# A change to a kernel

A Trainium2 kernel in raw Bass. Each change is traced through the code before it is run; then its result is given, and at the end why.

## The inputs

From the reference program:

~~~python
D_MODEL = 1024
BATCH = 1
SEQ = 1024
DEPTH = 2
DEC_BATCH = 8
DEC_SEQ = 1
PAST_LEN = 4096
PAGE_SIZE = 128
N_META = 16
N_A_LAYERS = DEPTH // 2
N_B_LAYERS = DEPTH - N_A_LAYERS
HG_HEADS = 8
HG_KDIM = 128
HG_VDIM = D_MODEL // HG_HEADS
HG_FDIM = HG_HEADS * HG_KDIM
HG_CHUNK = 64
LB_FLOOR = 1e-30
MLA_HEADS = 8
KV_LORA = 256
Q_LORA = 384
NOPE_DIM = 128
ROPE_DIM = 64
V_DIM = 128
ROPE_THETA = 10000.0
ATTN_SCALE = (NOPE_DIM + ROPE_DIM) ** -0.5
Q_BLOCK = 128
MASK_VALUE = -1e30
D_FF = 4 * D_MODEL
EPS = 1e-6
kernel_name = "yoco_hgrn2_mla_decoder_step"
~~~

The reference program's inputs, by name, type and shape:

~~~text
x_prompt: float32 [1, 1024, 1024]
x_sample: float32 [8, 1, 1024]
state_hgrn: float32 [1, 8, 8, 128, 128]
cache_ckv: float32 [320, 128, 256]
cache_krope: float32 [320, 128, 64]
page_table: int32 [8, 32]
meta_tokens: float32 [16, 1024]
norm_mix: float32 [2, 1024]
norm_mlp: float32 [2, 1024]
norm_final: float32 [1024]
hg_wq: float32 [1, 1024, 1024]
hg_wf: float32 [1, 1024, 1024]
hg_wi: float32 [1, 1024, 1024]
hg_wg: float32 [1, 1024, 1024]
hg_gnorm: float32 [1, 1024]
hg_wo: float32 [1, 1024, 1024]
hg_lower_bounds: float32 [1, 1024]
norm_kv: float32 [1024]
w_dkv: float32 [1024, 256]
kv_norm: float32 [256]
w_kr: float32 [1024, 64]
w_uk: float32 [256, 8, 128]
w_uv: float32 [256, 8, 128]
w_dq: float32 [1, 1024, 384]
q_norm: float32 [1, 384]
w_uq: float32 [1, 384, 8, 192]
w_o: float32 [1, 1024, 1024]
w_up: float32 [2, 1024, 4096]
w_down: float32 [2, 4096, 1024]
~~~

## The kernel

This version passes the check below. Parts that the changes do not touch are left out, as marked.

~~~python
from contextlib import ExitStack
import numpy as np
import concourse.bass as bass
from concourse import mybir
F32 = mybir.dt.float32
F32R = mybir.dt.float32r
I32 = mybir.dt.int32
ALU = mybir.AluOpType
ACT = mybir.ActivationFunctionType
AX = mybir.AxisListType
P = 128
D = 1024
# ... lines 13 to 20 left out
FULL = PROMPT // P
# ... lines 22 to 119 left out
def split_blocks(k, pool, count, widths=(WB, WB), first=0):
    nc, n0, per = k.nc, k.n_w + first, len(widths)
    assert n0 % 2 == 0 and per % 2 == 0 and count % per == 0
    with pool.Fori(0, count // per) as i:
        for j, width in enumerate(widths):
# ... lines 125 to 127 left out
            raw, high, low = (w[:, slot, 0:width] for w in (k.w_raw, k.w_hi, k.w_lo))
            nc.gpsimd.tensor_copy(high, raw).then_inc(k.w_hi_done, 1)
            pool.wait_ge(k.w_hi_done, n + 1)
            nc.gpsimd.tensor_tensor(low, raw, high, ALU.subtract).then_inc(k.w_split, 1)
def split_block(k, pool, n, width):
    nc, slot = k.nc, n % 2
    raw, high, low = (w[:, slot, 0:width] for w in (k.w_raw, k.w_hi, k.w_lo))
    pool.wait_ge(k.w_loaded[slot], (n // 2 + 1) * 16)
    pool.wait_ge(k.w_used, n + 1)
    nc.gpsimd.tensor_copy(high, raw).then_inc(k.w_hi_done, 1)
    pool.wait_ge(k.w_hi_done, n + 1)
    nc.gpsimd.tensor_tensor(low, raw, high, ALU.subtract).then_inc(k.w_split, 1)
def split_scaled(k, pool, n, width, gain, count):
    nc, slot = k.nc, n % 2
    raw, high, low = (w[:, slot, 0:KD * width] for w in (k.w_raw, k.w_hi, k.w_lo))
# ... lines 143 to 147 left out
    nc.gpsimd.tensor_copy(high, raw).then_inc(k.w_hi_done, 1)
    pool.wait_ge(k.w_hi_done, n + 1)
    nc.gpsimd.tensor_tensor(low, raw, high, ALU.subtract).then_inc(k.w_split, 1)
# ... lines 151 to 220 left out
def load_tokens(k):
# ... lines 222 to 224 left out
    with ExitStack() as mem:
# ... lines 226 to 229 left out
        first, last, consts, ident_in, filled = (k.sem(n) for n in (
            "x_first", "x_last", "consts", "ident_in", "filled"))
# ... lines 232 to 237 left out
        with nc.Block() as block:
# ... lines 239 to 248 left out
            def _(act):
                act.dma_start(k.ident[:, :], dr["ident"]).then_inc(ident_in, 16)
                for dst, src in small:
                    act.dma_start(dst[:, :] if dst.shape != src.shape else dst, src,
                                  allow_slow_non_contiguous=True).then_inc(consts, 16)
# ... lines 254 to 256 left out
                act.wait_ge(consts, 16 * len(small))
# ... lines 258 to 307 left out
UNIT_NAMES = ("v0 v1 i0 i1 v2 i2 i3 i4 i5 half whole0 whole1 k0 k1 k2 kv0 kv1 kv2 one0 one1 "
              "late o0 o1 o2 sums back0 back1 back2").split()
# ... lines 310 to 325 left out
def hgrn(k, w_out):
# ... lines 327 to 335 left out
    with ExitStack() as mem:
# ... lines 337 to 347 left out
        S = sb("S", [P, NT + 1, P])
# ... lines 349 to 361 left out
        consts = sem("consts")
# ... lines 363 to 382 left out
        with nc.Block() as block:
# ... lines 384 to 416 left out
            def _(pe):
# ... lines 418 to 443 left out
                def inner_scores(h, u, lhs, rhs, tail):
# ... lines 445 to 447 left out
                    if tail:
                        makers.append(lambda m: part(m, 0, FULL * SIDE, lhs, FULL * P, rhs, FULL * P, TAIL))
# ... lines 450 to 573 left out
            def _(act):
                for j in range(SIDES):
                    at = slice(j * SIDE, (j + 1) * SIDE)
                    act.dma_start(level_mask[at, :, :], dr["level_mask"][at, 0:INNER, at]).then_inc(consts, 16)
                for dst, src in ((lb[:, :, 0], dr["hg_lower_bounds"][0]), (g_head[:, :], dr["hg_gnorm"][0])):
                    act.dma_start(dst, src.rearrange("(t p) -> p t", p=P),
                                  allow_slow_non_contiguous=True).then_inc(consts, 16)
# ... lines 581 to 693 left out
                def high(head):
                    src = o_head[:, :] if head >= HEADS - 2 else o_back[:, head, :]
                    if head >= HEADS - 2:
                        act.wait_ge(o_ready, head + 1)
                    else:
                        act.wait_ge(back[head], 16)
                    nc.scalar.activation(k.xg_hi[:, head, :], src, ACT.Copy).then_inc(k.hi_ready, 1)
                h = HEADS - 1
                for slot in range(SLOTS):
                    rec(h, slot)
                    if slot == 0:
                        act.wait_ge(k.g_done, g_out0)
                        for head in EARLY_HEADS:
                            high(head)
                    elif slot == 1:
                        evac(h, 3)
                high(h)
                act.wait_ge(s_stored, 32 * HEADS + 32)
            @block.vector
            def _(dve):
# ... lines 714 to 726 left out
                dve.wait_ge(consts, (SIDES + 2) * 16)
# ... lines 728 to 1023 left out
        a_there, a_hi_there, a_ready = (k.sem(f"{n}{layer}") for n in ("a_there", "a_hi_there", "a_ready"))
# ... lines 1025 to 1178 left out
def latents(k, keys):
# ... lines 1180 to 1186 left out
    with ExitStack() as mem:
# ... lines 1188 to 1201 left out
        csq, csq_added, c_root, c_done, c_hi, kr_lin, roped, kr_hi, consts, tok_there = (
            k.sem("c_" + n) for n in ("sq", "added", "root", "done", "hi", "kr_lin", "roped", "kr_hi",
                                      "consts", "tok"))
        c_lin, cleared = k.sem("c_lin"), k.sem("c_cleared")
        with nc.Block() as block:
# ... lines 1207 to 1229 left out
            def _(act):
                act.wait_ge(cleared, 1)
                for at in (0, ROPE):
                    act.dma_start(keys.cos[at:at + ROPE, :], dr["cos"]).then_inc(consts, 16)
                    act.dma_start(keys.sin[at:at + ROPE, :], dr["sin"]).then_inc(consts, 16)
                    act.dma_start(keys.rot[at:at + ROPE, at:at + ROPE], dr["rot"]).then_inc(consts, 16)
                act.dma_start(g_c[:, :], dr["kv_norm"].rearrange("(t p) -> p t", p=P),
                              allow_slow_non_contiguous=True).then_inc(consts, 16)
# ... lines 1238 to 1261 left out
            def _(pe):
# ... lines 1263 to 1284 left out
                pe.wait_ge(consts, 112)
                turn_product(k, pe, (g0 + G_TURN, (g0 + G_TURN) % 2), rot, kr32, kr_lin, 1)
                product(4, G_Q1)
                g, outs, w = g0 + G_Q2, banks(k, (g0 + G_Q2) % 2), w_parts(k, 1, P)
                pe.wait_ge(k.w_split, w0 + 5 + 3)
                pe.wait_ge(k.g_free, g - 1)
                for t in range(KD):
                    last = products(nc, outs, w, x, (t,), KD)
                    if t == KD - 1:
                        last.then_inc(k.g_done, 1)
                    if t == 0:
                        free_block(k, pe, g)
                        pe.wait_ge(c_done, KC)
                        pe.wait_ge(roped, 1)
                    for i in range(2 * t, min(2 * t + 2, NT)):
                        turn_token_tile(i)
            @block.vector
            def _(dve):
                link = Chain(dve, k.dve_chain, k.n_dve)
                def take_query(t):
                    g = g0 + Q_AT[t]
                    dve.wait_ge(k.g_done, g + 1)
                    nc.vector.tensor_tensor(in3(q32[:, t, :]), tile(k, g % 2), in3(k.rstd[:, :]),
                                            ALU.mult).then_inc(k.g_free, 1)
                link(nc.vector.memset(keys.pick[:, :, :], 0.0))
                for c in range(NB):
                    link(nc.vector.memset(keys.pick[c * SIDE:(c + 1) * SIDE, c, :], 1.0 / SIDE))
                norm_dve_root(k, dve, sq[:, 0, :], k.rstd[:, :], nn0)
                for t in range(KC):
                    g = g0 + G_C + t
                    dve.wait_ge(k.g_done, g + 1)
                    nc.vector.tensor_tensor(in3(c32[:, t, :]), tile(k, g % 2), in3(k.rstd[:, :]),
                                            ALU.mult).then_inc(k.g_free, 1)
                    dve.wait_ge(k.g_free, g + 1)
                    dve.sem_inc(c_lin, 1)
                dve.wait_ge(csq, KC)
                link(nc.vector.tensor_tensor(sq[:, 0, :], sq[:, 0, :], sq[:, 1, :], ALU.add))
                dve.sem_inc(csq_added, 1)
                g = g0 + G_R
                dve.wait_ge(k.g_done, g + 1)
                nc.vector.tensor_tensor(in3(kr32[:, :]), tile(k, g % 2, ROPE), in3(k.rstd[0:ROPE, :]),
                                        ALU.mult).then_inc(k.g_free, 1)
                dve.wait_ge(k.g_free, g + 1)
                dve.sem_inc(kr_lin, 1)
                dve.wait_ge(c_root, 1)
                nc.vector.reciprocal(total[:, :], total[:, :]).then_inc(k.g_free, 1)
                dve.wait_ge(k.g_free, g0 + G_CN + 1)
                dve.wait_ge(consts, 112)
                for t in range(KC):
                    nc.vector.scalar_tensor_tensor(out=c32[:, t, :], in0=c32[:, t, :], scalar=g_c[:, t:t + 1],
                                                   in1=total[:, :], op0=ALU.mult,
                                                   op1=ALU.mult).then_inc(c_done, 1)
                take_query(0)
                dve.wait_ge(c_done, KC)
                link(nc.vector.tensor_copy(k.ckv_one[:, :, :], c32[:, :, SEQ:NTOK]))
                g = g0 + G_TURN
                dve.wait_ge(k.g_done, g + 1)
                rope_parts(k, link, dve, kr32[:, :], tile(k, g % 2, ROPE), cos, sin, sq[0:ROPE, 1, :],
                           kr32[:, :])
                nc.vector.tensor_copy(k.kr_one[:, :], kr32[:, SEQ:NTOK]).then_inc(k.g_free, 1)
                dve.sem_inc(roped, 1)
                for t in range(KC):
                    dve.wait_ge(c_hi, t + 1)
                    link(nc.vector.tensor_tensor(keys.c_lo[:, t, :], c32[:, t, :], keys.c_hi[:, t, :],
                                                 ALU.subtract))
                dve.wait_ge(kr_hi, 2)
                link(nc.vector.tensor_tensor(keys.kr_lo[0:ROPE, :], kr32[:, :], keys.kr_hi[0:ROPE, :],
                                             ALU.subtract))
                link(nc.vector.tensor_copy(keys.kr_lo[ROPE:P, :], keys.kr_lo[0:ROPE, :]))
                take_query(1)
                take_query(2)
                dve.wait_ge(k.g_free, g0 + N_G)
                k.n_dve = link.base + link.n
    k.n_w += 6
    k.n_scaled += 6
    k.n_g += N_G
    k.n_m += NT
    k.m_read = [m_read[b] + (NT + 1 - b) // 2 for b in range(2)]
    k.n_norm += 1
    k.n_stored += 96
# ... lines 1365 to 1370 stand in the diff
def between(s):
    h, step = s // FULL, s % FULL
    p = h // 2 + 1
    if h + 1 == HEADS:
        return (), ()
    q, kn = (lambda c: ("q", h + 1, c)), (lambda c: ("k", h + 1, c))
    v, rope, turn = (lambda c: ("v", p, c)), (lambda c: ("rope", p, c)), (lambda c: ("turn", p, c))
    if h % 2 == 0:
        table = (((q(0),), (q(1),)), ((q(2),), (kn(0),)), ((), (kn(1),)), ((v(0),), (v(1),)),
                 ((), ()), ((), ()), ((), (v(2),)), ((), (v(3),)))
        return table[step] if 2 * p < HEADS else tuple(tuple(x for x in side if x[0] != "v") for side in table[step])
    return ((((rope(0),), (rope(1),)), ((rope(2),), (q(0),)), ((turn(0),), (q(1),)), ((turn(1),), (turn(2),)),
             ((q(2),), (kn(0),)), ((kn(1),), ()), ((), ()), ((), ()))[step])
# ... lines 1384 to 1408 stand in the diff
        for a in range(-(-(unit(s)[1] + 1) // 4)):
            turn_at[s, a] = n_turns
            n_turns += 1
        if s % 4 == 0 and s:
            turn_at["o", s // 4 - 1] = n_turns
            n_turns += 1
    turn_at["o", UNITS // 4 - 1] = n_turns
    def turns(s):
        return [(turn_at[s, a // 4], range(a, min(a + 4, unit(s)[1] + 1))) for a in range(0, unit(s)[1] + 1, 4)]
    block_of = {("k", 0): 0, ("v", 0): 1, ("rope", 0): 2, ("q", 0): 3}
    for h in range(1, HEADS):
        block_of["q", h] = 4 + 6 * ((h - 1) // 2) + (0 if h % 2 else 4)
        block_of["k", h] = block_of["q", h] + 1
        if h % 2 and h + 1 < HEADS:
            block_of["v", (h + 1) // 2] = block_of["q", h] + 2
            block_of["rope", (h + 1) // 2] = block_of["q", h] + 3
    n_blocks = len(block_of)
    last_piece = {("q", NB - 1), ("k", 1), ("v", 3), ("rope", NB - 1)}
    cq = {"hi": k.xg_hi, "lo": k.xg_lo}
    ckv = {"hi": keys.c_hi, "lo": keys.c_lo}
    w_of = {"hi": k.w_hi, "lo": k.w_lo}
    qn = [{"hi": k.xg_hi[:, 3 + b, :], "lo": k.xg_lo[:, 3 + b, :]} for b in range(2)]
    kn = [{"hi": k.xg_hi[:, 5 + b, :], "lo": k.xg_lo[:, 5 + b, :]} for b in range(2)]
    qr = [k.xg_hi[:, 7, :], k.xg_lo[:, 7, :]]
    kr = (keys.kr_lo[:, :], keys.kr_hi[:, :])
    flat = k.G[:, :, :, :].rearrange("p a b n -> p (a b) n")
    with ExitStack() as mem:
        def sb(name, shape, dt=F32):
            return mem.enter_context(nc.sbuf_tensor(name, shape, dt))
        assert nc.sbuf_base == keys.end
        v = sb("a_v", [P, 2, FULL, 2 * P])
        prob = sb("prob", [P, 2, SEQ])
        pt = sb("a_pt", [P, FULL, P])
        o_rows = sb("a_o_rows", [P, 4, P])
        o_head = sb("a_o_head", [P, 2, 4 * P])
        cq_sq = nc.alloc_sbuf_tensor_at("a_cq_sq", [P, 2, T], F32, offset=keys.end + CQ_SQ_AT)
        qr32 = sb("a_qr32", [P, T])
        q32 = sb("a_q32", [P, 2, TC])
        turned = sb("a_turned", [P, TC])
        causal = sb("causal", [P, P])
        root_rows = turned[0:NB * SIDE, :]
        top, bottom, total, share = (sb("a_" + n, [P, 4]) for n in ("top", "bottom", "total", "share"))
        def sem(n):
            return k.sem("a_" + n)
        consts, rope_half = sem("consts"), sem("rope_half")
        piece_done, piece_out = sem("piece_done"), sem("piece_out")
        hi_there, low_there, roped = sem("hi_there"), sem("low_there"), sem("roped")
        scored, max_there, exp_there = sem("scored"), sem("max"), sem("exp")
        turn_done, turn_out = sem("turn_done"), sem("turn_out")
        valued, o_there = sem("valued"), sem("o_there")
        summed, rooted, inverted, back, back_out = (sem(n) for n in ("summed", "rooted", "inverted", "back", "back_out"))
        def cq_of(t):
            return keys.q32[:, t, :]
        def cq_gain(t):
            return k.g_q[:, t:t + 1]
        def cq_square(t):
            return cq_sq[:, t % 2, :]
        o_stored = [sem("o_stored0"), sem("o_stored1")]
        def cols(c, n=TC):
            return slice(c * n, (c + 1) * n)
        def slot(s):
            return k.G[:, :, :, :].rearrange("p a b n -> p (a b n)")[:, (s % 2) * 1024:(s % 2 + 1) * 1024]
        def bank(x):
            n = number[x]
            return flat[:, FIRST_BANKS[n] if n < len(FIRST_BANKS) else FILL_BANK, :]
        def before_in_bank(x):
            n = number[x]
            at = list(FIRST_BANKS) + [FILL_BANK] * (len(pieces) - len(FIRST_BANKS))
            return max([j + 1 for j in range(n) if at[j] == at[n]], default=0)
        with nc.Block() as block:
            @block.sync
            def _(sp):
                def load_q(b, h):
                    load_block(k, sp, w0 + b, b % 2, KQ, NOPE,
                               w_uq[:, h, 0:NOPE].rearrange("(t p) n -> p t n", p=P))
                def load_k(b, h):
                    load_block(k, sp, w0 + b, b % 2, KC, P, w_uk[:, h, :].rearrange("(t p) n -> p t n", p=P))
                def load_v(b, p):
                    load_block(k, sp, w0 + b, b % 2, KC, 2 * P,
                               w_uv[:, 2 * p:2 * p + 2, :].rearrange("(t p) o n -> p t (o n)", p=P))
                def load_rope(b, p):
                    sp.wait_ge(k.w_split, w0 + b + 1)
                    dst = k.w_raw[:, b % 2, 0:KQ * P].rearrange("p (t o n) -> p t o n", t=KQ, n=ROPE)
                    for a, there in enumerate((rope_half, k.w_loaded[b % 2])):
                        sp.dma_start(dst[:, :, a, :], w_uq[:, 2 * p + a, NOPE:NOPE + ROPE].rearrange(
                            "(t p) n -> p t n", p=P)).then_inc(there, 16)
                        if a == 0:
                            sp.wait_ge(rope_half, (p + 1) * 16)
                load_rope(2, 0)
                load_q(3, 0)
                for h in range(1, HEADS):
                    if h % 2 == 0:
                        load_rope(block_of["rope", h // 2], h // 2)
                    load_q(block_of["q", h], h)
                    load_k(block_of["k", h], h)
                    if h % 2 and h + 1 < HEADS:
                        load_v(block_of["v", (h + 1) // 2], (h + 1) // 2)
                sp.wait_ge(k.w_split, w0 + n_blocks + 2)
                w_kv = k.w_raw[:, :, :].rearrange("p a n -> p (a n)").rearrange("p (t h n) -> p t h n", t=KC, n=P)
                sp.dma_start(w_kv, w_uk.rearrange("(t p) h n -> p t h n", p=P)).then_inc(k.uk_in, 16)
            @block.gpsimd
            def _(pool):
                for b, width in ((1, KC * 2 * P), (2, KQ * P), (3, KQ * P)):
                    split_block(k, pool, w0 + b, width)
                split_blocks(k, pool, 18, (KQ * P, KC * P, KC * 2 * P, KQ * P, KQ * P, KC * P), first=4)
                split_blocks(k, pool, 2, (KQ * P, KC * P), first=22)
            @block.tensor
            def _(pe):
                def q_piece(x, w_slot):
                    _, h, c = x
                    return products(nc, [bank(x)[:, 0:TC]], w_parts(k, w_slot, P),
                                    lambda part, t, _: cq[part][:, t, cols(c)], range(KQ), KQ)
                def k_piece(x, w_slot):
                    _, h, c = x
                    return products(nc, [bank(x)], w_parts(k, w_slot, P),
                                    lambda part, t, _: ckv[part][:, t, cols(c, KEY_COLS_1)], range(KC), KC)
                def v_piece(x, w_slot):
                    _, p, c = x
                    for a in range(2):
                        j = 2 * c + a
                        last = products(nc, [bank(x)[:, a * 2 * P:(a + 1) * 2 * P]],
                                        lambda part, t: ckv[part][:, t, j * P:(j + 1) * P],
                                        lambda part, t, _: w_of[part][:, w_slot, t * 2 * P:(t + 1) * 2 * P],
                                        range(KC), KC)
                    return last
                def turn_piece(x):
                    _, p, c = x
                    pe.wait_ge(piece_out, number["rope", p, c] + 1)
                    return nc.tensor.matmul(bank(x)[:, 0:TC], keys.rot[:, :], qr32[:, cols(c)], start=True, stop=True)
                def piece(x):
                    pe.wait_ge(piece_out, before_in_bank(x))
                    kind = x[0]
                    if kind == "turn":
                        last = turn_piece(x)
                    else:
                        b = block_of[kind, x[1]]
                        if x[2] == 0:
                            pe.wait_ge(k.w_split, w0 + b + 3)
                        last = {"q": q_piece, "rope": q_piece, "k": k_piece, "v": v_piece}[kind](x, b % 2)
                    last.then_inc(piece_done, 1)
                def scores(s):
                    h, i = unit(s)
                    b, q, n_keys = h % 2, cols(i, P), (i + 1) * P
                    if s >= 2:
# ... lines 1553 to 1558 stand in the diff
                            nc.tensor.matmul(slot(s)[:, at], qn[b][x][:, q], kn[b][y][:, at],
                                             start=((x, y) == ORDER[0]), stop=False)
                        for y in range(2):
                            ins = nc.tensor.matmul(slot(s)[:, at], qr[b][:, q], kr[y][:, at], start=False, stop=(y == 1))
                    ins.then_inc(scored, 1)
                def turn_probs(s):
                    pe.wait_ge(exp_there, s + 1)
                    for g, tiles in turns(s):
                        if g >= 2:
                            pe.wait_ge(turn_out, g - 1)
                        for x, j in enumerate(tiles):
                            ins = pe.transpose(k.M[:, g % 2, cols(x, P)], prob[:, s % 2, cols(j, P)], k.ident[:, :])
                        ins.then_inc(turn_done, 1)
                def turn_out_rows(r):
                    g = turn_at["o", r]
                    pe.wait_ge(o_there, 4 * r + 4)
                    pe.wait_ge(turn_out, g - 1)
                    for x in range(4):
                        ins = pe.transpose(k.M[:, g % 2, cols(x, P)], o_rows[:, x, :], k.ident[:, :])
                    ins.then_inc(turn_done, 1)
                def values(s):
                    h, i = unit(s)
                    pe.wait_ge(turn_out, turns(s)[-1][0] + 1)
                    pe.wait_ge(o_there, s)
                    if s % (2 * FULL) == 0:
                        pe.wait_ge(piece_out, number["v", h // 2, 3] + 1)
                    for j in range(i + 1):
# ... lines 1586 to 1592 stand in the diff
                    piece(x)
                pe.wait_ge(k.sq_added, sq0 + KQ)
                for c in range(NB):
                    last = nc.tensor.matmul(k.M[c * SIDE:(c + 1) * SIDE, 0, 0:TC], k.ones[:, 0:SIDE],
                                            qr32[:, cols(c)], start=True, stop=True)
                last.then_inc(summed, 1)
                pe.wait_ge(k.x_ready, x0 + KQ)
                for x in FIRST_ROPE:
                    piece(x)
                pe.wait_ge(inverted, 1)
                for c in range(NB):
                    if c == 2:
# ... lines 1605 to 1613 stand in the diff
                    after_scores, after_values = between(s)
                    turn_probs(s)
                    if s + 2 < UNITS:
                        scores(s + 2)
                    if s % 4 == 0 and s:
                        turn_out_rows(s // 4 - 1)
                    for x in after_scores:
                        piece(x)
                    values(s)
                    for x in after_values:
                        piece(x)
                turn_out_rows(UNITS // 4 - 1)
            @block.scalar
            def _(act):
                act.dma_start(causal[:, :], dr["causal"]).then_inc(consts, 16)
                def high(x):
                    kind, h, c = x
                    if h >= 2:
                        act.wait_ge(scored, FULL * (h - 1))
                    if kind == "q":
                        act.wait_ge(piece_out, number[x] + 1)
                        nc.scalar.activation(qn[h % 2]["hi"][:, cols(c)], q32[:, c % 2, :], ACT.Copy).then_inc(hi_there, 1)
                    elif kind == "k":
                        act.wait_ge(piece_done, number[x] + 1)
                        nc.scalar.activation(kn[h % 2]["hi"][:, cols(c, KEY_COLS_1)], bank(x), ACT.Copy).then_inc(hi_there, 1)
                def split_high(h):
                    at = slice((h % 2) * ROPE, (h % 2 + 1) * ROPE)
                    act.wait_ge(roped, h // 2 + 1)
                    if h >= 2:
                        act.wait_ge(scored, FULL * (h - 1))
                    nc.scalar.activation(qr[h % 2][at, :], qr32[at, :], ACT.Copy).then_inc(hi_there, 1)
                def exps(s):
                    n_keys = (unit(s)[1] + 1) * P
                    act.wait_ge(max_there, s + 1)
                    if s >= 2:
                        act.wait_ge(turn_done, turns(s - 2)[-1][0] + 1)
                    nc.scalar.activation(prob[:, s % 2, 0:n_keys], slot(s)[:, 0:n_keys], ACT.Exp,
                                         bias=bottom[:, s % 4:s % 4 + 1], scale=ATTN_SCALE,
                                         accum_out=total[:, s % 4:s % 4 + 1]).then_inc(exp_there, 1)
                def copy_turned(s):
                    if s:
                        act.wait_ge(valued, s)
                    for g, tiles in turns(s):
                        n = len(tiles)
                        act.wait_ge(turn_done, g + 1)
                        nc.scalar.activation(pt[:, tiles[0]:tiles[0] + n, :],
                                             k.M[:, g % 2, 0:n * P].rearrange("p (j n) -> p j n", n=P),
                                             ACT.Copy).then_inc(turn_out, 1)
                def copy_rows(r):
                    g = turn_at["o", r]
                    act.wait_ge(turn_done, g + 1)
                    if r >= 2:
                        act.wait_ge(o_stored[r % 2], r // 2 * 16)
                    nc.scalar.activation(o_head[:, r % 2, :], k.M[:, g % 2, :], ACT.Copy).then_inc(turn_out, 1)
                def store_rows(r):
                    act.wait_ge(turn_out, turn_at["o", r] + 1)
                    act.dma_start(scratch[r // 2, :, cols(r % 2, 4 * P)], o_head[:, r % 2, :]).then_inc(o_stored[r % 2], 16)
                for t in range(KQ):
                    norm_act_tile(k, act, t, cq_of, cq_gain, cq_square, k.xg_hi, sq0)
                for x in FIRST_K:
                    high(x)
                act.wait_ge(summed, 1)
                nc.scalar.activation(root_rows, k.M[0:NB * SIDE, 0, 0:TC], ACT.Sqrt, bias=k.eps[0:NB * SIDE, 0:1],
                                     scale=1.0 / QL).then_inc(rooted, 1)
# ... lines 1678 to 1686 stand in the diff
                    after_scores, after_values = between(s)
                    copy_turned(s)
                    if s % 4 == 0 and s:
                        copy_rows(s // 4 - 1)
                    for x in after_scores:
                        if x[0] in "qk":
                            high(x)
                    if s + 2 < UNITS:
                        exps(s + 2)
                    if s % 4 == 0 and s:
                        store_rows(s // 4 - 1)
                    for x in after_values:
                        if x[0] in "qk":
# ... lines 1700 to 1707 stand in the diff
                    act.wait_ge(o_stored[b], HEADS * 16)
            @block.vector
            def _(dve):
                link = Chain(dve, k.dve_chain, k.n_dve)
                def freed(x):
                    if (x[0], x[2]) in last_piece:
                        dve.sem_inc(k.w_used, 1)
                def q_out(x):
                    _, h, c = x
                    at = q32[:, c % 2, :]
                    dve.wait_ge(piece_done, number[x] + 1)
                    nc.vector.tensor_tensor(at, bank(x)[:, 0:TC], k.rstd[:, cols(c)], ALU.mult).then_inc(piece_out, 1)
                    freed(x)
                    dve.wait_ge(piece_out, number[x] + 1)
                    if c == NB - 1:
                        nc.vector.tensor_copy(k.q_one[:, h, :], at[:, SEQ - c * TC:NTOK - c * TC])
                    dve.wait_ge(hi_there, high_at[x])
                    nc.vector.tensor_tensor(qn[h % 2]["lo"][:, cols(c)], at, qn[h % 2]["hi"][:, cols(c)], ALU.subtract)
                def k_out(x):
                    _, h, c = x
                    at = cols(c, KEY_COLS_1)
                    dve.wait_ge(hi_there, high_at[x])
                    nc.vector.tensor_tensor(kn[h % 2]["lo"][:, at], bank(x), kn[h % 2]["hi"][:, at],
                                            ALU.subtract).then_inc(piece_out, 1)
                    freed(x)
                def v_out(x):
                    _, p, c = x
                    dve.wait_ge(piece_done, number[x] + 1)
                    if p >= 2:
                        dve.wait_ge(valued, 2 * FULL * (p - 1))
                    nc.vector.tensor_copy(v[:, p % 2, 2 * c:2 * c + 2, :].rearrange("p a n -> p (a n)"),
                                          bank(x)).then_inc(piece_out, 1)
                    freed(x)
                def rope_out(x):
                    _, p, c = x
                    dve.wait_ge(piece_done, number[x] + 1)
                    nc.vector.tensor_tensor(qr32[:, cols(c)], bank(x)[:, 0:TC], k.rstd[:, cols(c)],
                                            ALU.mult).then_inc(piece_out, 1)
                    freed(x)
                def turn_out_piece(x):
                    _, p, c = x
                    at = cols(c)
                    dve.wait_ge(piece_done, number[x] + 1)
                    nc.vector.tensor_tensor(turned[:, :], bank(x)[:, 0:TC], keys.sin[:, at], ALU.mult).then_inc(piece_out, 1)
                    link(nc.vector.tensor_tensor(qr32[:, at], qr32[:, at], keys.cos[:, at], ALU.mult))
                    link(nc.vector.tensor_tensor(qr32[:, at], qr32[:, at], turned[:, :], ALU.add))
                    if c == NB - 1:
                        dve.sem_inc(roped, 1)
                        for a in range(2):
                            nc.vector.tensor_copy(k.qr_one[:, 2 * p + a, :], qr32[a * ROPE:(a + 1) * ROPE, SEQ:NTOK])
                def split_low(h):
                    at, other = (slice(a * ROPE, (a + 1) * ROPE) for a in (h % 2, 1 - h % 2))
                    dve.wait_ge(hi_there, high_at["split", h, 0])
                    nc.vector.tensor_tensor(qr[h % 2][other, :], qr32[at, :], qr[h % 2][at, :],
                                            ALU.subtract).then_inc(low_there, 1)
                def out(x):
                    {"q": q_out, "k": k_out, "v": v_out, "rope": rope_out, "turn": turn_out_piece}[x[0]](x)
                def maxima(s):
                    i = unit(s)[1]
                    b = slice(s % 4, s % 4 + 1)
                    own = slot(s)[:, cols(i, P)]
                    dve.wait_ge(scored, s + 1)
                    link(nc.vector.tensor_tensor(own, own, causal[:, :], ALU.add))
                    link(nc.vector.reduce_max(top[:, b], slot(s)[:, 0:(i + 1) * P], AX.X))
                    nc.vector.tensor_scalar(bottom[:, b], top[:, b], -ATTN_SCALE, None, ALU.mult).then_inc(max_there, 1)
                def rows_out(s):
                    b = slice(s % 4, s % 4 + 1)
                    dve.wait_ge(exp_there, s + 1)
                    link(nc.vector.reciprocal(share[:, b], total[:, b]))
                    dve.wait_ge(valued, s + 1)
                    if s % 4 == 0 and s:
# ... lines 1779 to 1785 stand in the diff
                    out(x)
# ... lines 1787 to 1795 stand in the diff
                    after_scores, after_values = between(s)
                    if s + 2 < UNITS:
                        maxima(s + 2)
                    for x in after_scores:
                        out(x)
                    rows_out(s)
                    for x in after_values:
# ... lines 1803 to 1810 stand in the diff
    k.n_x += KQ
SPAN = 4
CHUNKS = 2
TILES = PAGES // CHUNKS
GROUPS_1 = TILES // SPAN
RING = 4
TURNED = 6
LANE = 32
KEY_COLS = SPAN * KV
PAIR_COLS = SPAN * P
EARLY = SEQ // (SPAN * P)
def spans_of(n):
    return [n] if n < EARLY else [EARLY + (n - EARLY) * GROUPS_1 + j for j in range(GROUPS_1)]
def chunk_of(u):
    return u if u < EARLY else EARLY + (u - EARLY) // GROUPS_1
def sample_attention(k, scratch):
    nc, dr = k.nc, k.dram
    every = DEC * CHUNKS
    steps = EARLY + every
    with ExitStack() as mem:
        def sb(name, shape, dt=F32):
            return mem.enter_context(nc.sbuf_tensor(name, shape, dt))
        pages = sb("pages", [P, RING, TILES * KV])
        ropes = sb("ropes", [P, RING, TILES * ROPE])
        turned = sb("keys_turned", [P, TURNED, KEY_COLS])
        ropes_turned = sb("ropes_turned", [P, TURNED // 2, PAIR_COLS])
        w_uv = sb("s_w_uv", [P, KC, HEADS, P])
        w_kv = k.w_raw[:, :, :].rearrange("p a n -> p (a n)").rearrange("p (t h n) -> p t h n", t=KC, n=P)
        spare_hi = nc.alloc_sbuf_tensor_at("spare_hi", [P, 2 * WB], F32, offset=k.w_hi_at)[:, :]
        spare_lo = nc.alloc_sbuf_tensor_at("spare_lo", [P, 2 * WB], F32, offset=k.w_lo_at)[:, :]
        uk_turned = spare_hi.rearrange("p (a n) -> p a n", n=P)
        q_all = k.rstd[:, 0:DEC * (KC + 2) * LANE].rearrange("p (b t n) -> p b t n", b=DEC, n=LANE)
        prob = sb("one_prob", [P, SPAN * P])
        pt = sb("one_pt", [P, SPAN, P])
        o_all = sb("o_all", [P, every, KV])
        tops, sums, weight_t = (sb("one_" + n, [P, CHUNKS, DEC]) for n in ("tops", "sums", "weight_t"))
        bottom = sb("one_bottom", [P, 2])
        lane = sb("lane", [P, HEADS])
        weight = sb("one_weight", [P, every, HEADS])
        own = sb("own", [DEC, KV])
        own_cross = sb("own_cross", [DEC, DEC, HEADS])
        own_score, own_share = (sb("own_" + n, [DEC, HEADS]) for n in ("score", "share"))
        own_weight = sb("own_weight", [DEC, DEC, HEADS])
        m_row, l_row = (sb(n, [DEC, CHUNKS, SPAN, LANE]) for n in ("m_row", "l_row"))
        m_top, l_all = (sb(n, [DEC, LANE]) for n in ("m_top", "l_all"))
        o_lat = spare_hi[:, 0:KC * HEADS * ONE].rearrange("p (t h n) -> p t h n", t=KC, n=ONE)
        o_one = sb("o_one", [P, HEADS, T - SEQ])
        parts = EARLY + 1
        c_rows = pages[:, RING - 1, 0:NT * KV].rearrange("p (t n) -> p t n", n=KV)
        kr_rows = ropes[:, RING - 1, 0:NT * ROPE]
        o_tail = spare_lo[:, 0:parts * KV].rearrange("p (a n) -> p a n", n=KV)
        tail_q, tail_qr = (spare_lo[:, at:at + 2 * P].rearrange("p (a n) -> p a n", n=P) for at in (768, 1024))
        tail_pt, tail_prob = spare_lo[0:TAIL, 1280:1280 + P], spare_lo[:, 1408:1408 + TAIL]
        late = sb("late", [P, TAIL])
        tail_tops, tail_sums, tail_weight = (sb("tail_" + n, [P, parts]) for n in ("tops", "sums", "weight"))
        tail_stat = sb("tail_stat", [P, 4])
        def sem(n):
            return k.sem("s_" + n)
        page_in = [sem(f"page_in{j}") for j in range(RING)]
        uv_in, own_in, cleared, rows_in, late_in = (sem(n) for n in ("uv_in", "own_in", "cleared", "rows_in", "late_in"))
        uk_done, uk_out, ql_done, ql_out = (sem(n) for n in ("uk_done", "uk_out", "ql_done", "ql_out"))
        own_done, own_out = sem("own_done"), sem("own_out")
        tail_q_out, tail_topped, tail_exped = sem("tail_q_out"), sem("tail_topped"), sem("tail_exped")
        tail_pt_done, tail_pt_out, tail_valued = sem("tail_pt_done"), sem("tail_pt_out"), sem("tail_valued")
        tail_rest, tail_weighed, tail_summed, tail_lat = (sem("tail_" + n) for n in ("rest", "weighed", "summed", "lat"))
        span_done = sem("span_done")
        span_out = [sem("span_out0"), sem("span_out1")]
        pair_done, pair_out = sem("pair_done"), sem("pair_out")
        scored, topped, exped = sem("scored"), sem("topped"), sem("exped")
        pt_done, pt_out = sem("pt_done"), sem("pt_out")
        valued, o_out = sem("valued"), sem("o_out")
        stat_done, stat_out, row_done, row_exp = (sem(n) for n in ("stat_done", "stat_out", "row_done", "row_exp"))
        w_done, w_out = sem("w_done"), sem("w_out")
        lat_done, lat_out = sem("lat_done"), sem("lat_out")
        last_done, last_out, written = sem("last_done"), sem("last_out"), sem("written")
        flat = k.G[:, :, :, :].rearrange("p a b n -> p (a b n)")
        S, T_BANK = k.M[:, 0, :], k.M[:, 1, :]
        R = flat[:, 4 * 512:5 * 512]
        O = flat[:, 5 * 512:6 * 512].rearrange("p (c n) -> p c n", c=CHUNKS)
# ... lines 1890 to 2273 left out
def finish(k):
# ... lines 2275 to 2278 left out
    with ExitStack() as mem:
# ... lines 2280 to 2283 left out
        stored, y_there, consts, summed, rooted = (k.sem("y_" + n) for n in (
            "stored", "there", "consts", "summed", "rooted"))
# ... lines 2286 to 2289 left out
        with nc.Block() as block:
# ... lines 2291 to 2303 left out
            def _(act):
                act.dma_start(gain[:, :], dr["norm_final"].unsqueeze(0).broadcast_to([P, D])).then_inc(consts, 16)
# ... lines 2306 to 2323 left out
            def _(dve):
                link = Chain(dve, k.dve_chain, k.n_dve)
                dve.wait_ge(consts, 16)
# ... lines 2327 to 2397 left out
~~~

## The check

Each version is built for the chip and then run in the instruction-level simulator with its race detector on. The run must end, and the outputs must be finite and agree with the reference within bounds. A version can fail by a data race, a semaphore race, a deadlock, NaN or inf, wrong values, a read of memory that it has not written, or a refusal by the build. The simulator fills memory that was never written with NaN and refuses most reads of bytes that still belong to an earlier tile.

## Change 1, to the kernel above

~~~diff
--- before.py
+++ after.py
@@ -1365,6 +1365,7 @@
 ORDER_ROWS = (3, 0, 2, 1, 7, 4, 6, 5)
 UNITS = HEADS * FULL
 KEY_COLS_1 = 512
+SPLIT_STEP = 4
 O_BANK, FILL_BANK = 4, 5
 def unit(s):
     return s // FULL, ORDER_ROWS[s % FULL]
@@ -1384,25 +1385,34 @@
 FIRST_K = tuple(("k", 0, c) for c in range(2))
 FIRST_V = tuple(("v", 0, c) for c in range(4))
 FIRST_ROPE, FIRST_Q, FIRST_TURN = (tuple((kind, 0, c) for c in range(NB)) for kind in ("rope", "q", "turn"))
-FIRST = FIRST_K + FIRST_V + FIRST_ROPE + FIRST_Q + FIRST_TURN
-FIRST_BANKS = (0, 1, 2, 3, 5, 4, 0, 1, 2, 3, 5, 4, 0, 1, 2)
+FIRST = FIRST_K + FIRST_V + FIRST_ROPE + FIRST_Q[:1] + FIRST_TURN + FIRST_Q[1:]
+FIRST_BANKS = (0, 1, 2, 3, 5, 4, 0, 1, 2, 3, 0, 1, 2, 5, 4)
 def prompt_attention(k, keys, scratch):
     nc, dr = k.nc, k.dram
     w0, sq0, x0 = k.n_w, k.n_sq, k.n_x
     assert w0 % 2 == 0 and k.w_held
     w_uq, w_uk, w_uv = dr["w_uq"][0], dr["w_uk"], dr["w_uv"]
     pieces = list(FIRST)
+    split_after = {}
     for s in range(UNITS):
         pieces += [x for side in between(s) for x in side]
+        if s % (2 * FULL) == SPLIT_STEP:
+            split_after[s] = s // FULL + 1
     number = {x: n for n, x in enumerate(pieces)}
     highs = []
-    for x in pieces:
+    def list_high(x):
         if x[0] in "qk":
             highs.append(x)
         if x[0] == "turn" and x[2] == NB - 1:
             highs.append(("split", 2 * x[1], 0))
-        if x[0] == "q" and x[1] % 2 and x[2] == 1:
-            highs.append(("split", x[1], 0))
+    for x in FIRST:
+        list_high(x)
+    for s in range(UNITS):
+        for side in between(s):
+            for x in side:
+                list_high(x)
+        if s in split_after:
+            highs.append(("split", split_after[s], 0))
     high_at = {x: n + 1 for n, x in enumerate(highs)}
     turn_at, n_turns = {}, 0
     for s in range(UNITS):
@@ -1553,6 +1563,7 @@
                         pe.wait_ge(exp_there, s - 1)
                     if i == ORDER_ROWS[0]:
                         pe.wait_ge(piece_out, number["k", h, 1] + 1)
+                        pe.wait_ge(low_there, h + 1)
                     for a in range(0, n_keys, 512):
                         at = slice(a, min(a + 512, n_keys))
                         for x, y in ORDER:
@@ -1586,7 +1597,6 @@
                         ins = nc.tensor.matmul(flat[:, O_BANK, 0:P], pt[:, j, :], v[:, h // 2 % 2, j, cols(h % 2, P)],
                                                start=(j == 0), stop=(j == i))
                     ins.then_inc(valued, 1)
-                pe.wait_ge(consts, 16)
                 pe.sem_inc(k.w_used, 1)
                 k.w_held = False
                 for x in FIRST_K + FIRST_V:
@@ -1605,9 +1615,8 @@
                         pe.wait_ge(back_out, 1)
                     nc.tensor.matmul(k.M[:, (c + 1) % 2, 0:TC], keys.pick[:, c, :], root_rows,
                                      start=True, stop=True).then_inc(back, 1)
-                for x in FIRST_Q + FIRST_TURN:
+                for x in FIRST_Q[:1] + FIRST_TURN + FIRST_Q[1:]:
                     piece(x)
-                pe.wait_ge(low_there, 1)
                 scores(0)
                 scores(1)
                 for s in range(UNITS):
@@ -1678,9 +1687,10 @@
                 for c in range(NB):
                     act.wait_ge(back, c + 1)
                     nc.scalar.activation(k.rstd[:, cols(c)], k.M[:, (c + 1) % 2, 0:TC], ACT.Copy).then_inc(back_out, 1)
-                for x in FIRST_Q:
+                high(FIRST_Q[0])
+                split_high(0)
+                for x in FIRST_Q[1:]:
                     high(x)
-                split_high(0)
                 exps(0)
                 exps(1)
                 for s in range(UNITS):
@@ -1700,8 +1710,8 @@
                             high(x)
                         if x[0] == "turn" and x[2] == NB - 1:
                             split_high(2 * x[1])
-                        if x[0] == "q" and x[1] % 2 and x[2] == 1:
-                            split_high(x[1])
+                    if s in split_after:
+                        split_high(split_after[s])
                 copy_rows(UNITS // 4 - 1)
                 store_rows(UNITS // 4 - 1)
                 for b in range(2):
@@ -1779,7 +1789,6 @@
                         dve.wait_ge(turn_done, turn_at["o", s // 4 - 1] + 1)
                     nc.vector.tensor_scalar(o_rows[:, unit(s)[1] % 4, :], flat[:, O_BANK, 0:P], share[:, b], None,
                                             ALU.mult).then_inc(o_there, 1)
-                dve.wait_ge(consts, 16)
                 for t in range(KQ):
                     norm_dve_tile(k, dve, t, cq_of, cq_gain, cq_square, k.xg_hi, k.xg_lo, qr32[:, :], sq0, x0)
                 for x in FIRST_K + FIRST_V:
@@ -1787,9 +1796,10 @@
                 dve.wait_ge(rooted, 1)
                 nc.vector.reciprocal(root_rows, root_rows).then_inc(inverted, 1)
                 dve.wait_ge(back_out, NB)
-                for x in FIRST_ROPE + FIRST_Q + FIRST_TURN:
+                for x in FIRST_ROPE + FIRST_Q[:1] + FIRST_TURN + FIRST_Q[1:]:
                     out(x)
                 split_low(0)
+                dve.wait_ge(consts, 16)
                 maxima(0)
                 maxima(1)
                 for s in range(UNITS):
@@ -1803,8 +1813,8 @@
                         out(x)
                         if x[0] == "turn" and x[2] == NB - 1:
                             split_low(2 * x[1])
-                        if x[0] == "q" and x[1] % 2 and x[2] == 1:
-                            split_low(x[1])
+                    if s in split_after:
+                        split_low(split_after[s])
                 k.n_dve = link.base + link.n
     k.n_w += n_blocks
     k.n_sq += KQ
~~~

### Trace

1. The diff, hunk by hunk.
- `SPLIT_STEP = 4` is a new constant.
- `FIRST` and `FIRST_BANKS` put the three turn pieces between q piece 0 and q pieces 1 and 2.
- `split_after` maps a step to an odd head. `highs` is rebuilt with the odd splits after both sides of that step.
- `scores` gains `pe.wait_ge(low_there, h + 1)` at each head's first unit. The single wait for 1 before `scores(0)` goes.
- PE loses `wait_ge(consts, 16)` and issues the first pieces in the new order.
- ACT runs `high(FIRST_Q[0])`, `split_high(0)`, then the other highs. Odd splits move to the end of steps in `split_after`.
- DVE moves its `consts` wait to just before `maxima(0)`, takes the new piece order, and moves the odd `split_low` calls.

2. Piece numbering. The 15 bank entries with 2 k, 4 v and three groups of NB give NB = 3. New numbers: k 0-1 in banks 0,1; v 2-5 in banks 2,3,5,4; rope 6-8 in 0,1,2; q0 is 9 in bank 3; turns 10-12 in 0,1,2; q1 is 13 in bank 5; q2 is 14 in bank 4. Each piece keeps its old bank. PE issues k, v, rope, q0, turns, q1, q2; DVE's `out` calls follow the same order. So `piece_done` and `piece_out` reach `number[x] + 1` at the right piece.

3. Bank reuse. `before_in_bank` gives q0 a wait of 4 (v1), turn 0 a wait of 7 (rope 0), turn 2 a wait of 9, q1 a wait of 5 (v2) and q2 a wait of 6 (v3). The first fill piece is number 15 in bank 5 and waits for 14, which is q1's evacuation. Each wait names the last user of that bank.

4. Can `scores(0)` overwrite a bank still being read? Unit 0 has i = 3, so 512 keys, bank 0; `scores(1)` has i = 0, bank 2. Turns 0 and 2 were last there. `low_there >= 1` comes from `split_low(0)`, which DVE issues after every first `out`. The engine queue is strict FIFO, and every turn read is followed by linked operations. `values(0)` writes bank 4 after this same wait, so q2's read from bank 4 is over.

5. Do the first turns deadlock against q? DVE `q_out(q0)` waits `hi_there >= high_at`. The list from `FIRST` is k0, k1, q0, split 0, q1, q2, giving 1, 2, 3, 4, 5, 6. ACT runs k0, k1, q0, split 0, q1, q2. ACT's `high(q0)` needs `piece_out >= 10`, incremented before DVE blocks on 3. `split_high(0)` needs `roped >= 1`, raised by DVE at turn 2, which needs nothing from ACT. DVE then blocks in q1 for 5, behind `split_high(0)` and `high(q1)`, both runnable. No cycle appears.

6. Data of that group. q0 and q2 share `q32[:, 0]`; q2's write follows DVE's wait for 3, so ACT has read q0, and DVE's own low subtraction lies several waited instructions earlier. `turned` aliases `root_rows`, which PE reads in the `back` matmuls. DVE passed `back_out >= NB`, and ACT raises that only after each `back`, so turn 0 may overwrite it. `split_high(0)` writes `xg_hi[:, 7]`, while remaining q pieces read `cq` tiles 0 to KQ-1 and ACT writes the qn tiles 3 and 4. Those are disjoint.

7. Is q's low half for head 0 complete at `scores(0)`? The subtraction carries no increment, but `split_low(0)` follows it on DVE and increments on completion. The same form is used for later heads, where `k_out` follows q. In-order execution on VectorE, a strict FIFO queue, supplies the order between those two instructions. The k low half is covered directly by `piece_out >= number + 1`.

8. Weight blocks. `freed` fires at k1, v3, rope 2, q2, so blocks 0,1,2,3 still free in order. q0 carries the `w_split` wait for block 3; q1 and q2 follow it on PE. Splitting block 3 needs the v block's release only, and the first fill block needs rope's. Turns use `keys.rot`, not a block.

9. The odd splits. `s % 16 == 4` gives s = 4, 20, 36, 52 for heads 1, 3, 5, 7. Even splits come at turn 2 with odd head and step 3: s = 11, 27, 43 for heads 2, 4, 6. The `low_there` order is thus 0,1,2,...,7, and `h + 1` is exact for every head.

10. Is `low_there` reachable at each wait? `scores(8)` is issued in PE's loop s = 6 and needs 2. DVE signals it at the end of s = 4, after `rows_out(4)`, which needs `valued >= 5`, already done by PE in loop 4. ACT's `split_high(1)` at s = 4 follows `exps(6)`, which needs `max_there` 7; DVE issues `maxima(6)` at the start of loop 4, on scores PE issued there. `scores(16)` at loop 14 needs 3, from s = 11. `scores(56)` at loop 54 needs 8, from s = 52. No circular chain.

11. High numbering in the loop. Builder order per s is both sides and then the odd split; ACT's order is after_scores, exps, after_values, then the split. At step 4 of an even head both sides are empty. Even splits are appended at turn 2, where ACT calls them directly after. `high_at` agrees.

12. Does the later odd split lose data in `qr32`? Head 1's rows must survive to s = 4; `rope(1, 0)` overwrites at s = 8 on DVE. DVE has then passed `split_low(1)`, which waited for ACT's read. Middle trip: head 3's rows are turned by s = 11, split at 20, overwritten at s = 24. Last: head 7 splits at 52 and no further rope follows.

13. Does the split overwrite `qr` under a matmul? `split_high(3)` waits `scored >= 16`, covering all of head 1's units 8..15, the previous readers of `qr[1]`. `split_high(7)` waits 48. `split_low` follows by `hi_there`. `split_high(1)` has no scored wait, yet no prior score reads `qr[1]`. The later write at s = 4 does make the old k `piece_out` wait insufficient for head 1, since k1 leaves at s = 2. The new `low_there` wait covers precisely that.

14. Waits removed. `consts` counts only the causal DMA. Its sole printed reader is `maxima`, and DVE's wait now stands ahead of `maxima(0)`. PE reads no causal data. PE's `sem_inc(k.w_used, 1)` still precedes DVE's `freed` increments through `piece_done`. Could something DVE writes early in the norm share bytes with causal? ACT writes `cq_sq` without ever waiting on `consts`, and `causal` has its own allocation; DVE's norm targets are `qr32` and xg tiles. `CQ_SQ_AT` is not printed, but the unaltered ACT writes already use `cq_sq` unguarded by that semaphore.

15. Weighing. No new operand form, space or bank is introduced. The riskiest new access is head 1's read of `qr[1]` at `scores(8)`, with the split now after k1; it is closed by `pe.wait_ge(low_there, h + 1)`. Next is bank 0 at `scores(0)`, closed by the same line with 1. The counts in steps 5, 9 and 11 match, so the expected result is a clean run.

Verdict before the run: it passes the check (chance of passing: 93 in 100).

### Result

The version passed the check. It also gave the right result on a Trainium2 chip.

## Why change 1 passed

A near version failed with a data race:

~~~text
RaceCondition: Single-core race (core 0)
READ(xg_lo_a) without proper synchronization with prior op WRITE(xg_lo_a) which is DVE instruction #925, but this READ is only synchronized with DVE instructions through #924.
Prior Instruction I-10549 : DVE TensorTensor wait:S[a_hi_there]>=12 out=[dt.float32r@xg_lo_a_set+7350:[[8400, 64], [1, 1050]]] in=[dt.float32@a_qr32_set+67200:[[1050, 64], [1, 1050]], dt.float32r@xg_lo_a_set+544950:[[8400, 64], [1, 1050]]] op=AluOpType.subtract  update:S[a_low_there]++1
[cut]
~~~

From that version to this one:

~~~diff
--- before.py
+++ after.py
@@ -1564,4 +1564,5 @@
                     if i == ORDER_ROWS[0]:
                         pe.wait_ge(piece_out, number["k", h, 1] + 1)
+                        pe.wait_ge(low_there, h + 1)
                     for a in range(0, n_keys, 512):
                         at = slice(a, min(a + 512, n_keys))
@@ -1617,5 +1618,4 @@
                 for x in FIRST_Q[:1] + FIRST_TURN + FIRST_Q[1:]:
                     piece(x)
-                pe.wait_ge(low_there, 1)
                 scores(0)
                 scores(1)
~~~

The fragile place is head 1's first score unit. Before the change, `split_low(1)` ran after q piece 1, ahead of head 1's k piece 1, so `pe.wait_ge(piece_out, number["k", h, 1] + 1)` also covered it. Now k piece 1 leaves at s = 2 and the split runs at s = 4, so that wait no longer reaches it. `pe.wait_ge(low_there, h + 1)` closes the gap.

The near version waited for `low_there` only once, with 1, before `scores(0)`. Its message names a DVE write that reads from partition 64 (67200 = 64 × 1050) and writes partitions 0 to 63 of `xg_lo` tile 7 (7350 = 7 × 1050). It waits for `a_hi_there` 12. The printed order puts `("split", 1, 0)` at exactly 12, so this is `split_low(1)`. The reader is likely `scores(8)`, issued in loop 6. By then PE's furthest waits are `o_there` 5 (`rows_out(4)`) and `exp_there` 7; its `piece_out` waits reach no later than s = 3 on DVE. The DVE write of `rows_out(4)` stands just before the split, which fits "through #924". Needing `low_there` 2 closes it. The rule, from the code and message: PE must be synchronized with DVE instructions through the producing write or a later one.

The trace in hindsight. The forecast was right. Step 13 decided it: the k `piece_out` wait no longer covers the split, and the new `low_there` wait does. The near version's message confirms it. Recounted: `low_there` 2 from s = 4 for `scores(8)`, 3 from s = 11 for `scores(16)` and 8 from s = 52 for `scores(56)`; the high counts 3, 4, 5, 6 of step 5; the bank waits 4, 7, 9, 5, 6 and 14 of step 3. Step 14 rested partly on the unprinted `CQ_SQ_AT`. The pass settles, for this version, its doubt about the moved `consts` wait and the deadlock doubts of steps 5 and 10.

To carry over. When a producer is moved later in its engine's stream, recount each consumer wait that covered it only through a neighbour's increment, and do so for every head, since a single wait before the first unit says nothing of later ones.
